# A change to a kernel

A Trainium2 kernel in Tile. Each change is traced through the code before it is run; then its result is given, and at the end why.

## The inputs

From the reference program:

~~~python
D_MODEL = 1024
BATCH = 1
SEQ = 2048
DEPTH = 1
DEC_BATCH = 8
DEC_SEQ = 1
PAST_LEN = 512
PAGE_SIZE = 128
D_MIX = D_MODEL
D_ATT = D_MIX // 2
D_CHK = D_MIX - D_ATT
HEAD_DIM = 64
N_HEADS = D_ATT // HEAD_DIM
CHUNK = 128
CH_GROUP = 128
N_GROUPS = D_CHK // CH_GROUP
Q_BLOCK = 128
EPS = 1e-6
SCALE = HEAD_DIM ** -0.5
SPLIT_IDX = (D_ATT, 2 * D_ATT, 3 * D_ATT, 3 * D_ATT + N_HEADS, 4 * D_ATT + N_HEADS,
             4 * D_ATT + N_HEADS + D_CHK, 4 * D_ATT + N_HEADS + 2 * D_CHK)
D_IN = 4 * D_ATT + N_HEADS + 3 * D_CHK
kernel_name = 'hymba_fox_chunk_gmlp_decode_step'
_drawn_inputs = setup_inputs
def setup_inputs(seed: int = 0) -> dict:
    key = jax.random.key(seed)
    ks = jax.random.split(key, 16)
    f32 = jnp.float32
    n_pages = PAST_LEN // PAGE_SIZE
    n_used = DEC_BATCH * n_pages
    n_phys = n_used + (n_used + 3) // 4
    nrm = jax.random.normal
    x_prompt = nrm(ks[0], (BATCH, SEQ, D_MODEL), f32)
    x_sample = nrm(ks[1], (DEC_BATCH, DEC_SEQ, D_MODEL), f32)
    cache_k = nrm(ks[2], (DEPTH, n_phys, PAGE_SIZE, N_HEADS, HEAD_DIM), f32)
    cache_v = nrm(ks[3], (DEPTH, n_phys, PAGE_SIZE, N_HEADS, HEAD_DIM), f32)
    cache_logf = jax.nn.log_sigmoid(3.0 + nrm(ks[4], (DEPTH, n_phys, PAGE_SIZE, N_HEADS), f32))
    page_table = jax.random.permutation(ks[5], n_phys)[:n_used].reshape(DEC_BATCH, n_pages).astype(jnp.int32)
    g_norm = 1.0 + 0.02 * nrm(ks[6], (DEPTH, D_MODEL), f32)
    w_in = nrm(ks[7], (DEPTH, D_MODEL, D_IN), f32) * D_MODEL ** -0.5
    b_f = 3.0 + 0.5 * nrm(ks[8], (DEPTH, N_HEADS), f32)
    g_q = 1.0 + 0.02 * nrm(ks[9], (DEPTH, HEAD_DIM), f32)
    g_k = 1.0 + 0.02 * nrm(ks[10], (DEPTH, HEAD_DIM), f32)
    g_v = 1.0 + 0.02 * nrm(ks[11], (DEPTH, D_CHK), f32)
    w_s = nrm(ks[12], (DEPTH, N_GROUPS, CHUNK, CHUNK), f32) * CHUNK ** -0.5
    b_s = 1.0 + 0.1 * nrm(ks[13], (DEPTH, N_GROUPS, CHUNK), f32)
    w_out = nrm(ks[14], (DEPTH, D_MIX, D_MODEL), f32) * D_MIX ** -0.5
    return {'x_prompt': x_prompt, 'x_sample': x_sample, 'cache_k': cache_k, 'cache_v': cache_v,
            'cache_logf': cache_logf, 'page_table': page_table, 'g_norm': g_norm, 'w_in': w_in,
            'b_f': b_f, 'g_q': g_q, 'g_k': g_k, 'g_v': g_v, 'w_s': w_s, 'b_s': b_s, 'w_out': w_out}
def setup_inputs(seed=0):
    import zlib
    import numpy as np
    out = dict(_drawn_inputs(seed))
    spreads = {}
    factors = {'cache_logf': 3.08, 'g_norm': 2.721, 'g_q': 25.047, 'g_v': 7.463}
    for name, (base, spread) in spreads.items():
        noise = np.random.default_rng([zlib.crc32(name.encode()), seed]).standard_normal(out[name].shape)
        drawn = base * np.exp(spread * noise) if base else spread * noise
        out[name] = __import__('jax').numpy.asarray(drawn.astype(out[name].dtype))
    for name, factor in factors.items():
        out[name] = (out[name] * factor).astype(out[name].dtype)
    return out
~~~

## The kernel

This version passes the check below. Parts that the changes do not touch are left out, as marked.

~~~python
from contextlib import ExitStack
from itertools import chain
import concourse.bass as bass
import concourse.tile as tile
from concourse import bass_utils, mybir
from concourse.masks import make_identity
from concourse._compat import with_exitstack
F32 = mybir.dt.float32
F32R = mybir.dt.float32r
BF16 = mybir.dt.bfloat16
I32 = mybir.dt.int32
AF = mybir.ActivationFunctionType
ALU = mybir.AluOpType
AX = mybir.AxisListType
PSUM = bass.MemoryType.PSUM
DRAM = bass.MemoryType.DRAM
P = 128
SEQ = 2048
D = 1024
KT = D // P
NT = SEQ // P
NH = 8
HD = 64
NG = 4
EPS = 1e-6
SCALE = HD ** -0.5
BIG = 1e30
DB = 8
NPG = 4
D_IN = 3592
OQ, OK, OV, OF = 0, 512, 1024, 1536
OZA, OU, OGV, OZC = 1544, 2056, 2568, 3080
NCP = 2
FILL = 0.41
FILL7 = 0.42
LAG = 6400.0
AVB = 4
NPAIR = 3
WK = 10
FGAP = 1500.0
NSC = 2
NTP = 3
NAV = 2
KB0 = (0, 4, 12, 24)
QCS = (0, 1, 2, 3)
DSUM = 4
AHEAD = 0.6
QLEAD = 3
PRE = 1.2
DEC = (3300, 10000, 8000, 28000)
DSTART = 2
OAHEAD = 2
KORDER = (4, 5, 6, 7, 0, 1, 2, 3)
WOENG = ('act',)
OFIRST = 1
PAIRS = (14,)
KSTART = 8
PACE = 800.0
SSTART = 10000.0
NBET = 2
GLAG = 2500.0
RLAG = 2800.0
LAG2 = [0.0] * 14 + [1500.0, 6000.0]
TLAG = 1300.0
TLAG0 = 1300.0
ACLAG = 5000.0
@with_exitstack
def hymba_step(ctx, tc, x_prompt, x_sample, cache_k, cache_v, cache_logf, page_table, g_norm, w_in,
# ... lines 69 to 84 left out
    lfs_out = logf_sample[0].rearrange("b s h -> (b s) h")
    gvs_out = gv_sample[0].rearrange("b s g c -> (b s) (g c)")
    ck = cache_k[0].rearrange("n p h d -> n p (h d)")
    cv = cache_v[0].rearrange("n p h d -> n p (h d)")
    clf = cache_logf[0]
    const = ctx.enter_context(tc.tile_pool(name="const", bufs=1))
    big = ctx.enter_context(tc.tile_pool(name="big", bufs=16))
    med = ctx.enter_context(tc.tile_pool(name="med", bufs=11))
    wk = ctx.enter_context(tc.tile_pool(name="wk", bufs=WK))
    sm = ctx.enter_context(tc.tile_pool(name="sm", bufs=12))
    dr = ctx.enter_context(tc.tile_pool(name="dr", bufs=1, space=DRAM))
    cnt = [0]
    def tname(t):
        cnt[0] += 1
        return f"{t}_{cnt[0]}"
    def s8(dt=F32, t="s8"):
        return big.tile([P, 2048], dt, tag="s8", name=tname(t))
    def s4(dt=F32, t="s4"):
        return med.tile([P, D], dt, tag="s4", name=tname(t))
    def raw2():
        return med.tile([P, 512], F32, tag="raw", bufs=3, name=tname("raw"))
    def s2(dt=F32, t="s2"):
        return wk.tile([P, 512], dt, tag="t2", name=tname(t))
    def small(n):
        return sm.tile([P, 8], F32, tag="sm", name=tname("sm"))[:, :n]
    pool_of = {}
    def bank(tag, n=512):
        pool, bufs = pool_of[tag]
        return pool.tile([P, n], F32, tag=tag, bufs=bufs, name=tname(tag))
    class Pe:
        clock = 0.0
        waiting = []
        given = 0
        decode, side, steps = 1e12, 1e12, None
    def pe(ns):
        Pe.clock += ns
    def later(ns, fn):
        Pe.given += 1
        Pe.waiting.append((Pe.clock + ns, Pe.given, fn))
        Pe.waiting.sort(key=lambda w_: w_[:2])
    def pump(all_=False):
        while Pe.waiting and (all_ or Pe.waiting[0][0] <= Pe.clock):
            Pe.waiting.pop(0)[2]()
        if not all_ and Pe.clock >= Pe.side:
            m = next(mgen)
            mdone[0] += m
            Pe.side = Pe.clock + PACE if mdone[0] < AHEAD * MT else 1e12
        if not all_ and Pe.clock >= Pe.decode:
            Pe.decode = Pe.clock + (next(Pe.steps, None) or 1e12)
    def mm(out, lhsT, rhs, start, stop, ns):
        nc.tensor.matmul(out, lhsT, rhs, start=start, stop=stop)
        pe(ns)
    def transpose(out, in_, idn):
        nc.tensor.transpose(out, in_, idn)
        pe(109)
    ctx.enter_context(tc.manual_schedule(engines={mybir.EngineType.PE}))
    zero1 = const.tile([P, 1], F32, name="zero1")
    nc.vector.memset(zero1, 0.0)
    nc.scalar.activation(sm.tile([P, 8], F32, tag="sm", name="junk0")[:, :1], zero1, AF.Square, bias=zero1)
    ident = const.tile([P, P], F32, name="ident")
    make_identity(nc, ident)
    identb = const.tile([P, P], BF16, name="identb")
# ... lines 147 to 151 left out
    maskb = const.tile([P, 2, P], BF16, name="maskb")
# ... lines 153 to 158 left out
    mhalf = const.tile([P, 8], F32, name="mhalf")
    nc.gpsimd.memset(mhalf, -0.5)
    pt_sb = const.tile([1, DB * NPG], I32, name="pt_sb")
    gT = const.tile([P, KT], F32, name="gT")
    nc.scalar.dma_start(gT, g_norm[0].rearrange("(k p) -> p k", p=P), allow_slow_non_contiguous=True)
    gqk = const.tile([P, 2, HD], F32, name="gqk")
    bfb = const.tile([P, NH], F32, name="bfb")
    gvT = const.tile([P, NG], F32, name="gvT")
    bsb = const.tile([P, NG, P], F32, name="bsb")
    w00 = const.tile([DB, NG], F32, name="w00")
    fz_all = const.tile([P, NT, NH], F32, name="fz_all")
    last = const.tile([NH, 4], F32, name="last")
    kbias = const.tile([P, NH, 40], F32, name="kbias")
    qref = const.tile([P, NH, 4], F32, name="qref")
    wst = s4(F32R, "wst").rearrange("s (g t) -> s g t", g=NG)
    hTs = const.tile([P, KT, 40], F32R, name="hTs")
    qk_hi = dr.tile([2 * 512, SEQ], F32, name="qk_hi")
    qk_lo = dr.tile([2 * 512, SEQ], F32, name="qk_lo")
    v_st = dr.tile([SEQ, 512], F32, name="v_st")
    mixT = dr.tile([512, SEQ], F32, name="mixT")
    mT = dr.tile([512, SEQ], F32, name="mT")
    zT = dr.tile([512, SEQ], F32, name="zT")
    aT = dr.tile([512, SEQ], F32, name="aT")
    cT = dr.tile([NH, SEQ], F32, name="cT")
    rT = dr.tile([NH, SEQ], F32, name="rT")
    p_s = dr.tile([DB, D_IN], F32, name="p_s")
    q_s = dr.tile([DB, 512], F32, name="q_s")
    kept = dr.tile([P, 512], F32, name="kept")
    ones_d = dr.tile([2, SEQ], F32, name="ones_d")
    mrow = dr.tile([NH, 2, SEQ], F32, name="mrow")
    lastd = dr.tile([NH, 4], F32, name="lastd")
    tiny = dr.tile([3, DB, NH], F32, name="tiny")
    def rstd_of(ss, n, rows, inv_n):
        r = small(n)[:rows]
        nc.gpsimd.tensor_scalar(r, ss, inv_n, EPS, op0=ALU.mult, op1=ALU.add)
        nc.gpsimd.tensor_tensor(r, r, mhalf[:rows, :n], op=ALU.pow)
        return r
    def split(hi, lo, src, eng):
        if eng == "act":
            nc.scalar.copy(hi, src)
        elif eng == "dve":
            nc.vector.tensor_copy(hi, src)
        else:
            nc.gpsimd.tensor_scalar(hi, src, 1.0, 0.0, op0=ALU.mult, op1=ALU.add)
        nc.vector.tensor_tensor(lo, src, hi.bitcast(F32), op=ALU.subtract)
    def split_weights(hi, lo, src, g, eng):
        if eng == "act":
            nc.scalar.activation(hi, src, AF.Copy, scale=g)
        else:
            nc.gpsimd.tensor_scalar(hi, src, g, 0.0, op0=ALU.mult, op1=ALU.add)
        nc.vector.scalar_tensor_tensor(lo, src, g, hi.bitcast(F32), op0=ALU.mult, op1=ALU.subtract)
    def log_sigmoid(out, z, rows, n, take):
        a, b, c, e = (take(n)[:rows] for _ in range(4))
        nc.vector.tensor_scalar(a, z, -1.0, None, op0=ALU.mult)
        nc.vector.tensor_tensor(a, a, z, op=ALU.min)
        nc.scalar.activation(e, a, AF.Exp, bias=zero1[:rows])
        yield
        nc.vector.tensor_scalar(b, e, 2.0, None, op0=ALU.add)
        nc.vector.reciprocal(b, b)
        yield
        nc.vector.tensor_tensor(b, b, e, op=ALU.mult)
        nc.vector.tensor_tensor(a, b, b, op=ALU.mult)
        yield
        nc.vector.tensor_scalar(c, a, 1.0 / 17.0, None, op0=ALU.mult)
        nc.vector.tensor_scalar(b, b, 2.0, None, op0=ALU.mult)
        for k in range(15, 1, -2):
            nc.vector.scalar_tensor_tensor(c, c, 1.0 / k, a, op0=ALU.add, op1=ALU.mult)
            if k % 4 == 1:
                yield
        nc.vector.scalar_tensor_tensor(c, c, 1.0, b, op0=ALU.add, op1=ALU.mult)
        yield
        nc.vector.scalar_tensor_tensor(out, z, 0.0, c, op0=ALU.min, op1=ALU.subtract)
    def load_unit(segs, raws=None, between=None):
        n = sum(m for _, m in segs)
        out = []
# ... lines 234 to 247 left out
    def norm_tile(xa, xv, rows=P):
        nc.sync.dma_start(xv, xa)
        junk = wk.tile([P, D], BF16, tag="t2", name=tname("junk"))[:rows]
        ss = small(1)[:rows]
        nc.scalar.activation(junk, xv, AF.Square, bias=zero1[:rows], accum_out=ss)
        r = rstd_of(ss, 1, rows, 1.0 / D)
        nc.vector.tensor_scalar(xv, xv, r, None, op0=ALU.mult)
        return xv
    xpair = {}
    def norm_prompt(i):
        if i < NT - 4:
            if i % 2 == 0:
                xpair[i // 2] = s8(t="xp")
            xv = xpair[i // 2][:, (i % 2) * D:(i % 2 + 1) * D]
        else:
            xv = s4(t="xt")
        return norm_tile(x[i * P:(i + 1) * P], xv)
# ... lines 265 to 278 left out
    def turn_sample(hv):
        pt = bank("tp")
        for k in range(KT):
            transpose(pt[:, k * DB:(k + 1) * DB], hv[:, k * P:(k + 1) * P], ident[:DB, :DB])
        p3 = pt[:, :KT * DB].rearrange("p (k t) -> p k t", k=KT)
        nc.vector.memset(hTs.bitcast(F32), 0.0)
        split(hTs[:, :, 0:DB], hTs[:, :, 32:32 + DB], p3, "act")
    def together(*gens):
        gens = list(gens)
        while gens:
            for g in list(gens):
                if next(g, None) is None:
                    gens.remove(g)
                else:
                    pump()
    def tok_products(unit, n, i):
        t = slice((i % 4) * P, (i % 4 + 1) * P)
        po = bank("acc")
        for k in range(KT):
            wh, wl = unit[k]
            hi, lo = (a[:, k % 4, t] for a in hT[i // 4][k // 4])
            mm(po[:, :n], hi, wh, k == 0, False, n * 0.422)
            mm(po[:, :n], hi, wl, False, False, n * 0.422)
            mm(po[:, :n], lo, wh, False, k == KT - 1, n * 0.422)
            yield 1
        return po
# ... lines 305 to 314 left out
        c0 = 0
# ... lines 316 to 318 left out
    def norm_factors(src, n, width, rows=P):
        sq = s2(t="sq")[:rows, :n * width]
        nc.scalar.activation(sq, src, AF.Square, bias=zero1[:rows])
        ss = small(n)[:rows]
        nc.vector.tensor_reduce(ss, sq.rearrange("p (n d) -> p n d", n=n), axis=AX.X, op=ALU.add)
        return rstd_of(ss, n, rows, 1.0 / width)
    def scaled(src, r, n, width, rows=P):
        o = s2(t="nrm")[:rows]
        ov = o[:, :n * width].rearrange("p (n d) -> p n d", n=n)
        nc.vector.tensor_tensor(ov, src.rearrange("p (n d) -> p n d", n=n),
                                r.unsqueeze(2).to_broadcast([rows, n, width]), op=ALU.mult)
        return o, ov
    def mul_g(ov, a, b, gap, width, rows=P):
        nc.vector.tensor_tensor(ov[:, a:b], ov[:, a:b], gap.unsqueeze(1).to_broadcast([rows, b - a, width]),
                                op=ALU.mult)
    def qkv_tile(u, unit, i):
# ... lines 335 to 341 left out
        if m:
            r = norm_factors(po[:, :m * HD], m, HD)
            cols = m * HD
            f0 = hs[0] * HD
            def scale():
                o, ov = scaled(po[:, :m * HD], r, m, HD)
                if nq:
# ... lines 349 to 353 left out
                def turn():
                    pt = bank("tp")
                    for j in range(m // 2):
                        transpose(pt[:, j * P:(j + 1) * P], o[:, j * P:(j + 1) * P], ident)
                    hi, lo = s2(F32R, "qkh")[:, :cols], s2(F32R, "qkl")[:, :cols]
                    split(hi, lo, pt[:, :cols], "act")
                    for src, dst in ((hi, qk_hi), (lo, qk_lo)):
                        nc.sync.dma_start(dst[f0:f0 + cols, t0:t0 + P].rearrange("(j p) t -> p j t", p=P),
                                          src.rearrange("p (j t) -> p j t", t=P).bitcast(F32))
# ... lines 363 to 373 left out
    def gv_tile(unit, i):
        po = yield from tok_products(unit, 512, i)
        r = norm_factors(po, NG, P)
        hi, lo = s2(F32R, "gvh"), s2(F32R, "gvl")
        def scale():
            o, _ = scaled(po, r, NG, P)
            split(hi, lo, o, "act")
# ... lines 381 to 398 left out
    def feat_steps(po, unit, f0, cp):
        for k in range(KT):
            wh, wl = unit[k]
            a, b = wh[:, f0:f0 + P], wl[:, f0:f0 + P]
            hi, lo = (t[:, k % 4] for t in hT[cp][k // 4])
            mm(po, a, hi, k == 0, False, 216)
            mm(po, a, lo, False, False, 216)
            mm(po, b, hi, False, k == KT - 1, 216)
            yield 648
    def twice_silu(po):
        th, sz = s2(t="th"), s2(t="sz")
        nc.scalar.activation(th, po, AF.Tanh, bias=zero1, scale=0.5)
        nc.vector.scalar_tensor_tensor(sz, th, 1.0, po, op0=ALU.add, op1=ALU.mult)
        return sz
    def cols_of(t, f, cp):
        return t[f * P:(f + 1) * P, cp * 512:(cp + 1) * 512]
    def u_steps(unit, f0, f, cp, tag, mx):
        nc.sync.dma_start(mx, cols_of(mixT, f, cp))
        po = bank(tag)
        yield from feat_steps(po, unit, f0, cp)
        nc.vector.scalar_tensor_tensor(mx, mx, 0.5, po, op0=ALU.mult, op1=ALU.mult)
    def zc_steps(unit, f0, f, cp, tag, mx):
        po = bank(tag)
        yield from feat_steps(po, unit, f0, cp)
        sz = twice_silu(po)
        nc.gpsimd.tensor_tensor(mx, mx, sz, op=ALU.mult)
        nc.sync.dma_start(cols_of(mT, f, cp), mx)
    def za_steps(unit, f0, f, cp, tag):
        po = bank(tag)
        yield from feat_steps(po, unit, f0, cp)
        nc.sync.dma_start(cols_of(zT, f, cp), twice_silu(po))
    def gates():
        css = []
        on = s2(t="on")[:8]
        nc.vector.memset(on, 1.0)
        nc.sync.dma_start(ones_d.rearrange("r (n t) -> (r n) t", n=4), on)
        ones8 = s2(t="ones8")[:NH]
        nc.vector.memset(ones8, 1.0)
        lf = s2(t="lf")[:, :NT * NH]
        lf3 = lf.rearrange("p (n h) -> p n h", h=NH)
        steps = log_sigmoid(lf, fz_all.rearrange("p n h -> p (n h)"), P, NT * NH, lambda n: s2(t="lsig")[:, :n])
        def step():
            if next(steps, 1) is None:
                later(GLAG, step)
            else:
                nc.sync.dma_start(lf_out.rearrange("(n p) h -> p n h", p=P), lf3, allow_slow_non_contiguous=True)
                later(3000, turn)
        def turn():
            for b in range(4):
                pt = bank("tp")
                for j in range(4):
                    transpose(pt[:NH, j * P:(j + 1) * P], lf3[:, 4 * b + j], ident)
                lT, cs = s2(t="lT")[:NH], s2(t="cs")[:NH]
                nc.scalar.copy(lT, pt[:NH])
                nc.vector.tensor_tensor_scan(cs, ones8, lT, 0.0 if b == 0 else last[:, b - 1:b],
                                             op0=ALU.mult, op1=ALU.add)
                nc.vector.tensor_copy(last[:, b:b + 1], cs[:, 511:512])
                nc.sync.dma_start(cT[:, b * 512:(b + 1) * 512], cs)
                css.append(cs)
            later(8000, turn_back)
        def turn_back():
            nc.sync.dma_start(lastd, last)
            nc.vector.memset(qref, 0.0)
            nc.sync.dma_start(qref[:, :, 1:4], lastd[:, 0:3].partition_broadcast(P),
                              allow_slow_non_contiguous=True)
            pt = bank("tp")
            for n in range(NT):
                transpose(pt[:, n * NH:(n + 1) * NH], css[n // 4][:, (n % 4) * P:(n % 4 + 1) * P], ident[:NH, :NH])
            cK = pt[:, :NT * NH].rearrange("p (n h) -> p h n", h=NH)
            for c in range(4):
                o, n = KB0[c], 4 * c + 4
                nc.vector.tensor_tensor(kbias[:, :, o:o + n], qref[:, :, c:c + 1].to_broadcast([P, NH, n]),
                                        cK[:, :, :n], op=ALU.subtract)
        later(GLAG, step)
    B = DB
    BH = DB * NH
    am_s = dr.tile([B, D], F32, name="am_s")
    z_s = dr.tile([B, 512], F32, name="z_s")
    o_s = dr.tile([B, NPG, NH * 576], F32, name="o_s")
    def silu2(z):
        th = s2(t="th")[:B]
        nc.scalar.activation(th, z, AF.Tanh, bias=zero1[:B], scale=0.5)
        nc.vector.scalar_tensor_tensor(th, th, 1.0, z, op0=ALU.add, op1=ALU.mult)
        return th
    def from_ps(o, n=512):
        t = s2(t="ps")[:B, :n]
        nc.sync.dma_start(t, p_s[:, o:o + n])
        return t
    def decode_gate():
        gvp = from_ps(OGV)
        gvn, _ = scaled(gvp, norm_factors(gvp, NG, P, rows=B), NG, P, rows=B)
        gvb = s2(t="gvb")[:B]
        nc.sync.dma_start(gvb, g_v[0].partition_broadcast(B))
        nc.vector.tensor_tensor(gvn, gvn, gvb, op=ALU.mult)
        nc.sync.dma_start(gvs_out, gvn)
        m2 = s2(t="m2")[:B]
        m3 = m2.rearrange("p (g c) -> p g c", g=NG)
        nc.vector.tensor_tensor(m3, gvn.rearrange("p (g c) -> p g c", g=NG),
                                w00.unsqueeze(2).to_broadcast([B, NG, P]), op=ALU.mult)
        nc.vector.tensor_tensor(m3, m3, bsb[:B, :, 0:1].to_broadcast([B, NG, P]), op=ALU.add)
        nc.vector.scalar_tensor_tensor(m2, m2, 0.5, from_ps(OU), op0=ALU.mult, op1=ALU.mult)
        nc.vector.tensor_tensor(m2, m2, silu2(from_ps(OZC)), op=ALU.mult)
        nc.sync.dma_start(am_s[:, 512:], m2)
        nc.sync.dma_start(z_s, silu2(from_ps(OZA)))
# ... lines 503 to 533 left out
    def page_loads(b, gs, jobs):
        prev = dmas.pop(0)
        for g in gs:
            at = pt_sb[0:1, b * NPG + g:b * NPG + g + 1]
            with (tc.issue_after(prev.ins) if prev is not None else ExitStack()):
                reg = nc.sync.value_load(at, min_val=0, max_val=n_phys - 1)
            for src, dst in jobs:
                ins = nc.sync.dma_start(dst(g), src[bass.ds(reg, 1)].rearrange("o p f -> (o p) f"))
        dmas.append(ins)
    def gates_and_scores(t):
        return (t[:, i * NPG * BH:(i + 1) * NPG * BH].rearrange("p (n m) -> p n m", n=NPG) for i in range(2))
    def decode_scores():
        keep = s2(t="keep")
        lfp, sc = gates_and_scores(keep)
        for b in range(B):
            hs = slice(b * NH, (b + 1) * NH)
            qb = s2(t="qb")
            nc.sync.dma_start(qb, q_s[b].partition_broadcast(P))
            for g in range(NPG):
                kb = s2(t="kb")
                page_loads(b, (g,), [(ck, lambda g: kb), (clf, lambda g: lfp[:, g, hs])])
                nc.gpsimd.tensor_tensor(kb, kb, qb, op=ALU.mult)
                nc.vector.tensor_reduce(sc[:, g, hs], kb.rearrange("p (n d) -> p n d", n=NH), axis=AX.X, op=ALU.add)
                yield DEC[0]
        nc.sync.dma_start(kept, keep)
    def decode_attention():
        keep = s8(t="keep")
        nc.sync.dma_start(keep[:, :512], kept)
        lfp, sc = gates_and_scores(keep)
        prT = keep[:, 512:896].rearrange("p (n m) -> p n m", n=NPG)
        nc.vector.memset(prT[:, :, BH:], 0.0)
        yield 5000
        one, lfT, cc = (s2(t=t)[:BH] for t in ("one", "lfT", "cc"))
        nc.vector.memset(one, 1.0)
        pt = bank("tp")
        for g in range(NPG):
            transpose(pt[:BH, g * P:(g + 1) * P], lfp[:, g], ident)
        nc.scalar.copy(lfT, pt[:BH])
        nc.vector.tensor_tensor_scan(cc, one, lfT, 0.0, op0=ALU.mult, op1=ALU.add)
        pt = bank("tp")
        for g in range(NPG):
            transpose(pt[:BH, g * P:(g + 1) * P], sc[:, g], ident)
        lg = s2(t="lg")[:BH]
        nc.vector.tensor_tensor(lg, cc, pt[:BH], op=ALU.add)
        own = small(8)[:BH]
        nc.sync.dma_start(own[:, 0:1], tiny[0].rearrange("b (h o) -> (b h) o", o=1))
        nc.sync.dma_start(own[:, 1:2], tiny[1].rearrange("b (h o) -> (b h) o", o=1))
        nc.vector.tensor_tensor(own[:, 0:1], own[:, 0:1], own[:, 1:2], op=ALU.add)
        nc.vector.tensor_tensor(own[:, 0:1], own[:, 0:1], cc[:, 511:512], op=ALU.add)
        nc.vector.tensor_reduce(own[:, 2:3], lg, axis=AX.X, op=ALU.min)
        nc.vector.tensor_tensor(own[:, 2:3], own[:, 2:3], own[:, 0:1], op=ALU.min)
        nc.scalar.activation(lg, lg, AF.Exp, bias=own[:, 2:3], scale=-1.0, accum_out=own[:, 3:4])
        nc.scalar.activation(own[:, 4:5], own[:, 0:1], AF.Exp, bias=own[:, 2:3], scale=-1.0)
        nc.vector.tensor_tensor(own[:, 5:6], own[:, 3:4], own[:, 4:5], op=ALU.add)
        nc.vector.reciprocal(own[:, 6:7], own[:, 5:6])
        nc.vector.tensor_scalar(lg, lg, own[:, 6:7], None, op0=ALU.mult)
        nc.vector.tensor_tensor(own[:, 7:8], own[:, 4:5], own[:, 6:7], op=ALU.mult)
        nc.sync.dma_start(tiny[2].rearrange("b (h o) -> (b h) o", o=1), own[:, 7:8])
        yield DEC[1]
        pt = bank("tp")
        for g in range(NPG):
            transpose(pt[:, g * BH:(g + 1) * BH], lg[:, g * P:(g + 1) * P], ident[:BH, :BH])
        nc.scalar.copy(prT[:, :, :BH], pt[:, :NPG * BH].rearrange("p (n m) -> p n m", n=NPG))
        for b in range(B):
            hs = slice(b * NH, (b + 1) * NH)
            vb = s8(t="vb").rearrange("p (g f) -> p g f", g=NPG)
            page_loads(b, range(NPG), [(cv, lambda g: vb[:, g])])
            def summed(b=b, vb=vb):
                po = bank("tp")
                for g in range(NPG):
                    mm(po[g * 32:(g + 1) * 32], prT[:, g, b * NH:b * NH + 32], vb[:, g], True, True, 216)
                t = s2(t="ob")
                nc.scalar.copy(t, po)
                for g in range(NPG):
                    nc.sync.dma_start(o_s[b, g, :NH * 512].rearrange("(n f) -> n f", n=NH), t[g * 32:g * 32 + NH])
            later(DEC[3], summed)
            yield DEC[2]
    def decode_out():
        am = s4(t="am")[:B]
        a2 = am[:, :512]
        nc.sync.dma_start(am[:, 512:], am_s[:, 512:])
        prs = small(NH)[:B]
        nc.sync.dma_start(prs, tiny[2])
        nc.vector.tensor_tensor(a2.rearrange("p (n d) -> p n d", n=NH),
# ... lines 618 to 628 left out
        pt = bank("tp")
# ... lines 630 to 650 left out
    def fill_weights(o):
        hi, lo = (s4(F32R, t).rearrange("p (k f) -> p k f", k=KT) for t in ("fh", "fl"))
        for half in range(2):
            raw = raw2().rearrange("p (k f) -> p k f", k=4)
            nc.sync.dma_start(raw, w[half * 512:(half + 1) * 512, o:o + P].rearrange("(k p) f -> p k f", p=P))
            for k in range(4):
                kk = 4 * half + k
                nc.gpsimd.tensor_scalar(raw[:, k], raw[:, k], gT[:, kk:kk + 1], 0.0, op0=ALU.mult, op1=ALU.add)
            sl = slice(4 * half, 4 * half + 4)
            nc.gpsimd.tensor_scalar(hi[:, sl], raw, 1.0, 0.0, op0=ALU.mult, op1=ALU.add)
            nc.gpsimd.tensor_tensor(lo[:, sl], raw, hi[:, sl].bitcast(F32), op=ALU.subtract)
        return [(hi[:, k], lo[:, k]) for k in range(KT)]
    def filler():
# ... lines 664 to 683 left out
        for cp in range(NCP, 4):
            mx = s2(t="mxu")
            yield from u_steps(units[0], 0, f, cp, "fl", mx)
            yield 0
            yield from zc_steps(units[1], 0, f, cp, "fl", mx)
            if cp == 3:
                break
            yield 0
            while "k2" not in heads.get(NH - 1, {}):
                yield -1
            load_out_weights(0)
    def fillers():
        yield from filler()
        load_out_weights(1)
        yield from out_tiles()
    fgen = fillers()
    debt, hold = [0.0], [0.0]
    def fill(ns):
        debt[0] += ns
        while debt[0] > 0 and Pe.clock >= hold[0]:
            got = next(fgen, None)
            if got is None or got < 0:
                debt[0] = 0.0
                return
            if got == 0:
                hold[0] = Pe.clock + FGAP
            debt[0] -= got
    def load_keys(h):
        k1, nb = s8(F32R, "k1"), s8(t="nb")
        b = 512 + h * HD
        nc.sync.dma_start(k1[:HD].bitcast(F32), qk_hi[b:b + HD])
        nc.sync.dma_start(k1[HD:].bitcast(F32), qk_lo[b:b + HD])
        nc.sync.dma_start(nb, cT[h].partition_broadcast(P))
        return dict(h=h, k1=k1, nb=nb)
    def load_values(hd):
        k2 = s8(F32R, "k2")
        h = hd["h"]
        b = 512 + h * HD
        nc.sync.dma_start(k2[:HD].bitcast(F32), qk_hi[b:b + HD])
        nc.sync.dma_start(k2[HD:HD + 2].bitcast(F32), ones_d)
        if h % 2 == 0:
            vst = s8(t="vst").rearrange("p (n e) -> p n e", e=P)
            nc.sync.dma_start(vst, v_st[:, h * HD:(h + 2) * HD].rearrange("(n p) e -> p n e", p=P))
            hd["vp"] = vst
        else:
            hd["vp"] = heads[h - 1]["vp"]
        hd.update(k2=k2, vst=hd["vp"][:, :, (h % 2) * HD:(h % 2 + 1) * HD])
    def pieces(nk):
        n = (nk + 511) // 512
        if nk % n == 0 and (nk // n) % 2 == 0 and nk // n >= 256:
            return [(a * (nk // n), nk // n) for a in range(n)]
        return [(a * 512, min(512, nk - a * 512)) for a in range(n)]
    def load_queries(h, c):
        while (h, c) not in shifted:
            if next(mgen, None) is None:
                pump(all_=True)
        t = s4(F32R, "q2")
        a, cs = h * HD, slice(c * 512, (c + 1) * 512)
        nc.sync.dma_start(t[:HD, :512].bitcast(F32), qk_hi[a:a + HD, cs])
        nc.sync.dma_start(t[HD:, :512].bitcast(F32), qk_hi[a:a + HD, cs])
        nc.sync.dma_start(t[:HD, 512:].bitcast(F32), qk_lo[a:a + HD, cs])
        nc.sync.dma_start(t[HD:HD + 2, 512:].bitcast(F32), mrow[h, :, cs])
        return t
    def load_hi(h, c):
        t = s4(F32R, "q1")
        a, cs = h * HD, slice(c * 1024, (c + 1) * 1024)
        nc.sync.dma_start(t[:HD].bitcast(F32), qk_hi[a:a + HD, cs])
        nc.sync.dma_start(t[HD:].bitcast(F32), qk_hi[a:a + HD, cs])
        return t
    def maxima(hd):
        h = hd["h"]
        mn = sm.tile([P, NT], F32, tag="mn", bufs=2, name=tname("mn"))
        nxt = load_hi(h, 0)
        for c in range(2):
            q = nxt
            if c == 0:
                nxt = load_hi(h, 1)
            for i in range(8 * c, 8 * c + 8):
                part = small(4)
                cut = pieces((i + 1) * P)
                for n, (c0, m) in enumerate(cut):
                    sp = bank("tp")[:, :m]
                    end = n == len(cut) - 1
                    mm(sp, q[:, (i % 8) * P:(i % 8 + 1) * P], hd["k1"][:, c0:c0 + m], True, not end, max(m, 256) * 0.422)
                    if end:
                        mm(sp[:, m - P:], identb, maskb[:, 0], False, True, 56)
                    nc.vector.tensor_tensor_reduce(out=sp, in0=sp, in1=hd["nb"][:, c0:c0 + m], scale=1.0,
                                                   scalar=(3.0e38 if n == 0 else part[:, n - 1:n]),
                                                   op0=ALU.add, op1=ALU.min,
                                                   accum_out=mn[:, i:i + 1] if end else part[:, n:n + 1])
                    yield m * 0.422
                if i % 4 == 3:
                    shifts(h, i // 4, mn)
    shifted = set()
    def shifts(h, c, mn):
        mx = sm.tile([P, 2, 4], F32R, tag="mx", bufs=2, name=tname("mx"))
        m4 = mn[:, 4 * c:4 * c + 4]
        md = small(4)
        nc.vector.tensor_scalar(md, m4, -1.0, qref[:, h, c:c + 1], op0=ALU.mult, op1=ALU.add)
        nc.vector.tensor_copy(mx[:, 0], md)
        nc.vector.tensor_tensor(mx[:, 1], md, mx[:, 0].bitcast(F32), op=ALU.subtract)
        def turn():
            shifted.add((h, c))
            pt = bank("tp")
            transpose(pt[:8, :P], mx.rearrange("p r n -> p (r n)").bitcast(F32), ident)
            t = s2(t="mt")[:8, :P]
            nc.scalar.copy(t, pt[:8, :P])
            for r in range(2):
                nc.sync.dma_start(mrow[h, r, c * 512:(c + 1) * 512].rearrange("(n p) -> n p", p=P), t[4 * r:4 * r + 4])
        later(1500, turn)
    avq = []
    def run_av(keep):
        while len(avq) > keep:
            avq.pop(0)()
    due = {}
    nt = [0]
    qload = {}
    def flush(slot, fn=None):
        if slot in due and fn in (None, due[slot]):
            due.pop(slot)()
    def values(hd):
        h = hd["h"]
        for at, c in enumerate(QCS):
            q = qload.pop((h, c))
            acc = accs[at % 2]
            st = {}
            for kt in range(4 * c + 4):
                if kt == 4 * c + 4 - QLEAD:
                    to = (h, QCS[at + 1]) if at < 3 else (h + 1, QCS[0])
                    if to[0] < NH:
                        qload[to] = load_queries(*to)
                n0 = max(0, kt - 4 * c) * P
                ns = max(512 - n0, 256) * 0.422
                sp = bank("sc")
                ks = slice(kt * P, (kt + 1) * P)
                mm(sp[:, n0:], hd["k1"][:, ks], q[:, n0:512], True, False, ns)
                if kt >= 4 * c:
                    mm(sp[:, n0:n0 + P], identb, maskb[:, 1], False, False, 56)
                mm(sp[:, n0:], hd["k2"][:HD + 2, ks], q[:HD + 2, 512 + n0:], False, True, ns)
                if kt == 0:
                    flush(at % 2)
                p = ring[nt[0] % len(ring)]
                nt[0] += 1
                nc.scalar.activation(p[:, n0:], sp[:, n0:], AF.Exp, bias=kbias[:, h, KB0[c] + kt:KB0[c] + kt + 1], scale=-1.0)
                if kt == 0:
                    p0 = p
                elif kt == 1:
                    if n0:
                        nc.gpsimd.memset(p[:, :n0], 0.0)
                        n0 = 0
                    nc.gpsimd.tensor_tensor(acc, p0, p, op=ALU.add)
                else:
                    eng = nc.vector if kt % DSUM == DSUM - 1 else nc.gpsimd
                    eng.tensor_tensor(acc[:, n0:], acc[:, n0:], p[:, n0:], op=ALU.add)
                def step(kt=kt, p=p, n0=n0, acc=acc, c=c, st=st, at=at):
                    if kt == 0:
                        st["av"] = bank("av")
                    av, fin = st["av"], kt == 4 * c + 3
                    e = kt % 2
                    mm(av[e * HD:(e + 1) * HD, n0:], hd["vst"][:, kt], p[:, n0:], kt < 2, kt >= 4 * c + 2,
                       (512 - n0) * 0.844)
                    if fin:
                        t = s2(t="at")
# ... lines 847 to 849 left out
                        def add_up():
                            pt = bank("tp")
                            for j in range(4):
                                transpose(pt[:, j * P:(j + 1) * P], acc[:, j * P:(j + 1) * P], ident)
                            rs = small(4)
                            nc.vector.tensor_reduce(rs, pt.rearrange("p (j k) -> p j k", j=4), axis=AX.X, op=ALU.add)
                            nc.vector.reciprocal(rs, rs)
                            def done():
                                pt = bank("tp")
                                transpose(pt[:4, :P], rs, ident)
                                t = s2(t="rt")[:4, :P]
                                nc.scalar.copy(t, pt[:4, :P])
                                nc.sync.dma_start(rT[h, c * 512:(c + 1) * 512].rearrange("(n p) -> n p", p=P), t)
                                if h == NH - 1:
                                    finished[0] += 1
                                    for i in range(OFIRST if finished[0] == 1 else 0):
                                        prepare(i)
                            later(2000, done)
                        due[at % 2] = add_up
                        later(ACLAG, lambda: flush(at % 2, add_up))
                avq.append(step)
                c0 = Pe.clock
                if kt % AVB == AVB - 1:
                    run_av(AVB)
                yield 2 * ns + Pe.clock - c0
    MT = 17408 * 0.422
    VT = 17408 * 0.422 * 4
    heads = {}
    def all_maxima():
        for h in range(NH):
            yield from maxima(heads[h])
            if h + 1 < NH:
                load_values(heads[h + 1])
    wo_hl = {}
    def load_out_weights(f):
        for n, k in enumerate(KORDER):
            if n % 2 == 0:
                t = s8(F32R, "wo")
            hi, lo = (t[:, (2 * (n % 2) + r) * 512:(2 * (n % 2) + r + 1) * 512] for r in range(2))
            raw = raw2()
            nc.sync.dma_start(raw, wo[k * P:(k + 1) * P, f * 512:(f + 1) * 512])
            split(hi, lo, raw, WOENG[n % len(WOENG)])
            wo_hl[k, f] = hi, lo
    def rows_of(t, t0):
        return t[:, t0:t0 + P].rearrange("(k p) t -> p k t", p=P)
# ... lines 895 to 898 left out
        m4, r4 = (s2(t=t).rearrange("p (k t) -> p k t", k=4) for t in ("m4", "r4"))
# ... lines 900 to 912 left out
    def out_products(i, hi, lo, tags):
        xy = s4(t="xy")
        nc.sync.dma_start(xy, x[i * P:(i + 1) * P])
        for f in range(2):
# ... lines 917 to 925 left out
            if i == NT - 1:
                nc.scalar.dma_start(y[i * P:(i + 1) * P, fs], xy[:, fs])
        if i < NT - 1:
            nc.scalar.dma_start(y[i * P:(i + 1) * P], xy)
    finished = [0]
    ins = {}
    def prepare(i):
        if i < NT and i not in ins and finished[0] > i // 4:
            ins[i] = out_inputs(i)
    last_phase = [False]
    def out_tiles():
        am = gs = None
        for i in range(NT):
            prepare(i)
            while i not in ins :
                yield -1
                prepare(i)
            for n in range(1, OAHEAD + 1):
                prepare(i + n)
            if i == DSTART:
                Pe.decode, Pe.steps = Pe.clock, decode_attention()
                decode_gate()
            if i == 13:
                for _ in Pe.steps:
                    pass
                pump(all_=True)
                am = decode_out()
            if i == 14:
# ... lines 954 to 956 left out
            if i == 14:
                next(gs, None)
    mgen = all_maxima()
    mdone = [0.0]
    SEGS = [[(0, 384)], [(384, 384)], [(768, 384)], [(1152, 392)],
            [(OGV, 512)], [(OU, 256), (OZC, 256)], [(OU + 256, 256), (OZC + 256, 256)], [(OZA, 512)]]
    WID = [sum(m for _, m in s) for s in SEGS]
    order = [3, 0, 1, 2, 4, 5, 6, 7]
    with ExitStack() as p1:
        psa = p1.enter_context(tc.tile_pool(name="psa", bufs=2, space=PSUM, reuse_waits="tile"))
        pool_of.update(acc=(psa, 4), tp=(psa, 2), pm=(psa, 2))
# ... lines 968 to 987 left out
        def mix_weights():
            wsp = bank("tp")
            for g in range(NG):
                transpose(wsp[:, g * P:(g + 1) * P], wsr[:, g * P:(g + 1) * P], ident)
            wsp3 = wsp.rearrange("s (g t) -> s g t", g=NG)
            split(wst[:, :, :P], wst[:, :, P:], wsp3, "act")
# ... lines 994 to 1045 left out
    psb = ctx.enter_context(tc.tile_pool(name="psb", bufs=1, space=PSUM, reuse_waits="tile"))
    pool_of.update(sc=(psb, NSC), tp=(psb, NTP), av=(psb, NAV), fl=(psb, 1))
    ring = []
    for t in [s8(t="p")] + [s4(t="p") for _ in range(NPAIR)]:
        ring += [t[:, a:a + 512] for a in range(0, t.shape[1], 512)]
    accs = [s2(t="acc") for _ in range(2)]
    Pe.side = 1e12
    while mdone[0] < AHEAD * MT:
        c = next(mgen)
        mdone[0] += c
        fill(c * PRE)
        pump()
    qload[0, QCS[0]] = load_queries(0, QCS[0])
    for h in range(NH):
        if h + 1 < NH:
            heads[h + 1] = load_keys(h + 1)
        vdone = 0.0
        for c in values(heads[h]):
            vdone += c
            fill(c * (FILL if h < NH - 1 else FILL7))
            pump()
            while mdone[0] / MT < min(h + vdone / VT + AHEAD, NH):
                m = next(mgen, None)
                if m is None:
                    mdone[0] = NH * MT
                    break
                mdone[0] += m
                fill(m * (FILL if h < NH - 1 else FILL7))
                pump()
    run_av(0)
    pump(all_=True)
    hold[0] = 0.0
    last_phase[0] = True
    for _ in fgen:
        pump()
_INS = ['x_prompt', 'x_sample', 'cache_k', 'cache_v', 'cache_logf', 'page_table', 'g_norm', 'w_in',
        'b_f', 'g_q', 'g_k', 'g_v', 'w_s', 'b_s', 'w_out']
_OUTS = [((1, 2048, 1024), 'float32'), ((8, 1, 1024), 'float32'), ((1, 1, 2048, 8, 64), 'float32'),
         ((1, 1, 2048, 8, 64), 'float32'), ((1, 1, 2048, 8), 'float32'), ((1, 8, 1, 8, 64), 'float32'),
         ((1, 8, 1, 8, 64), 'float32'), ((1, 8, 1, 8), 'float32'), ((1, 8, 1, 4, 128), 'float32')]
def kernel(**inputs):
# ... lines 1087 to 1093 left out
    for name in _INS:
        a = _np.ascontiguousarray(inputs[name])
        arrays[f"in_{name}_dram"] = a
        args.append(nc.dram_tensor(f"in_{name}_dram", a.shape, _mybir.dt.from_np(a.dtype), kind="ExternalInput").ap())
    for i, (shape, dtype) in enumerate(_OUTS):
        dt = _mybir.dt.from_np(_np.dtype(dtype))
        args.append(nc.dram_tensor(f"out_{i}_dram", shape, dt, kind="ExternalOutput").ap())
# ... lines 1101 to 1105 left out
~~~

## The check

Each version is built for the chip and then run in the instruction-level simulator with its race detector on. The run must end, and the outputs must be finite and agree with the reference within bounds. A version can fail by a data race, a semaphore race, a deadlock, NaN or inf, wrong values, a read of memory that it has not written, or a refusal by the build. The simulator fills memory that was never written with NaN and refuses most reads of bytes that still belong to an earlier tile. Tile gives a tile its slot at its first write; tiles of one tag take their slots in the order in which the code first writes them, while other ready work may be reordered; a deadlock over slots is found when the kernel is built. The race detector takes semaphore waits and drains, with what follows from them, as order. Queue order serves between TensorE's matmuls and transposes, except in the row-tile case below; on another engine it does not order a compute instruction's write after an earlier compute instruction's read, whatever the distance. It also counts as data races, when nothing orders them, two engines on one PSUM bank and 32-partition quadrant, reads included; two matmuls from different row tiles of one tiling mode into one bank and quadrant; and two Pool instructions in which different Q7 cores both read or both write the same 16 partitions, the cores being counted from each operand's start partition. A wait on an engine's compute instruction covers its earlier compute instructions. Most reads of SBUF or PSUM bytes last written under another tensor's name are refused, padding included.

## Change 1, to the kernel above

~~~diff
--- before.py
+++ after.py
@@ -34,21 +34,20 @@
 FILL = 0.41
 FILL7 = 0.42
 LAG = 6400.0
-AVB = 4
+AVB = 8
 NPAIR = 3
 WK = 10
 FGAP = 1500.0
 NSC = 2
 NTP = 3
 NAV = 2
-KB0 = (0, 4, 12, 24)
 QCS = (0, 1, 2, 3)
 DSUM = 4
 AHEAD = 0.6
 QLEAD = 3
 PRE = 1.2
-DEC = (3300, 10000, 8000, 28000)
-DSTART = 2
+DEC = (3300, 15000, 26000, 14000)
+DSTART = 22
 OAHEAD = 2
 KORDER = (4, 5, 6, 7, 0, 1, 2, 3)
 WOENG = ('act',)
@@ -56,6 +55,7 @@
 PAIRS = (14,)
 KSTART = 8
 PACE = 800.0
+NBIG = {"s8": 15, "vb": 2}
 SSTART = 10000.0
 NBET = 2
 GLAG = 2500.0
@@ -88,7 +88,7 @@
     cv = cache_v[0].rearrange("n p h d -> n p (h d)")
     clf = cache_logf[0]
     const = ctx.enter_context(tc.tile_pool(name="const", bufs=1))
-    big = ctx.enter_context(tc.tile_pool(name="big", bufs=16))
+    big = ctx.enter_context(tc.tile_pool(name="big", bufs=1))
     med = ctx.enter_context(tc.tile_pool(name="med", bufs=11))
     wk = ctx.enter_context(tc.tile_pool(name="wk", bufs=WK))
     sm = ctx.enter_context(tc.tile_pool(name="sm", bufs=12))
@@ -97,8 +97,8 @@
     def tname(t):
         cnt[0] += 1
         return f"{t}_{cnt[0]}"
-    def s8(dt=F32, t="s8"):
-        return big.tile([P, 2048], dt, tag="s8", name=tname(t))
+    def s8(dt=F32, t="s8", tag="s8"):
+        return big.tile([P, 2048], dt, tag=tag, bufs=NBIG[tag], name=tname(t))
     def s4(dt=F32, t="s4"):
         return med.tile([P, D], dt, tag="s4", name=tname(t))
     def raw2():
@@ -168,8 +168,6 @@
     w00 = const.tile([DB, NG], F32, name="w00")
     fz_all = const.tile([P, NT, NH], F32, name="fz_all")
     last = const.tile([NH, 4], F32, name="last")
-    kbias = const.tile([P, NH, 40], F32, name="kbias")
-    qref = const.tile([P, NH, 4], F32, name="qref")
     wst = s4(F32R, "wst").rearrange("s (g t) -> s g t", g=NG)
     hTs = const.tile([P, KT, 40], F32R, name="hTs")
     qk_hi = dr.tile([2 * 512, SEQ], F32, name="qk_hi")
@@ -179,14 +177,12 @@
     mT = dr.tile([512, SEQ], F32, name="mT")
     zT = dr.tile([512, SEQ], F32, name="zT")
     aT = dr.tile([512, SEQ], F32, name="aT")
-    cT = dr.tile([NH, SEQ], F32, name="cT")
+    kx = dr.tile([NH, 4, SEQ], F32, name="kx")
     rT = dr.tile([NH, SEQ], F32, name="rT")
     p_s = dr.tile([DB, D_IN], F32, name="p_s")
     q_s = dr.tile([DB, 512], F32, name="q_s")
     kept = dr.tile([P, 512], F32, name="kept")
-    ones_d = dr.tile([2, SEQ], F32, name="ones_d")
     mrow = dr.tile([NH, 2, SEQ], F32, name="mrow")
-    lastd = dr.tile([NH, 4], F32, name="lastd")
     tiny = dr.tile([3, DB, NH], F32, name="tiny")
     def rstd_of(ss, n, rows, inv_n):
         r = small(n)[:rows]
@@ -428,12 +424,11 @@
         yield from feat_steps(po, unit, f0, cp)
         nc.sync.dma_start(cols_of(zT, f, cp), twice_silu(po))
     def gates():
-        css = []
-        on = s2(t="on")[:8]
-        nc.vector.memset(on, 1.0)
-        nc.sync.dma_start(ones_d.rearrange("r (n t) -> (r n) t", n=4), on)
         ones8 = s2(t="ones8")[:NH]
         nc.vector.memset(ones8, 1.0)
+        for r in range(2, 4):
+            for b in range(4):
+                nc.sync.dma_start(kx[:, r, b * 512:(b + 1) * 512], ones8)
         lf = s2(t="lf")[:, :NT * NH]
         lf3 = lf.rearrange("p (n h) -> p n h", h=NH)
         steps = log_sigmoid(lf, fz_all.rearrange("p n h -> p (n h)"), P, NT * NH, lambda n: s2(t="lsig")[:, :n])
@@ -453,22 +448,10 @@
                 nc.vector.tensor_tensor_scan(cs, ones8, lT, 0.0 if b == 0 else last[:, b - 1:b],
                                              op0=ALU.mult, op1=ALU.add)
                 nc.vector.tensor_copy(last[:, b:b + 1], cs[:, 511:512])
-                nc.sync.dma_start(cT[:, b * 512:(b + 1) * 512], cs)
-                css.append(cs)
-            later(8000, turn_back)
-        def turn_back():
-            nc.sync.dma_start(lastd, last)
-            nc.vector.memset(qref, 0.0)
-            nc.sync.dma_start(qref[:, :, 1:4], lastd[:, 0:3].partition_broadcast(P),
-                              allow_slow_non_contiguous=True)
-            pt = bank("tp")
-            for n in range(NT):
-                transpose(pt[:, n * NH:(n + 1) * NH], css[n // 4][:, (n % 4) * P:(n % 4 + 1) * P], ident[:NH, :NH])
-            cK = pt[:, :NT * NH].rearrange("p (n h) -> p h n", h=NH)
-            for c in range(4):
-                o, n = KB0[c], 4 * c + 4
-                nc.vector.tensor_tensor(kbias[:, :, o:o + n], qref[:, :, c:c + 1].to_broadcast([P, NH, n]),
-                                        cK[:, :, :n], op=ALU.subtract)
+                ch, cl = s2(F32R, "ch")[:NH], s2(F32R, "cl")[:NH]
+                split(ch, cl, cs, "act")
+                for r, t in enumerate((ch, cl)):
+                    nc.sync.dma_start(kx[:, r, b * 512:(b + 1) * 512], t.bitcast(F32))
         later(GLAG, step)
     B = DB
     BH = DB * NH
@@ -557,7 +540,7 @@
                 yield DEC[0]
         nc.sync.dma_start(kept, keep)
     def decode_attention():
-        keep = s8(t="keep")
+        keep = s8(t="keep", tag="vb")
         nc.sync.dma_start(keep[:, :512], kept)
         lfp, sc = gates_and_scores(keep)
         prT = keep[:, 512:896].rearrange("p (n m) -> p n m", n=NPG)
@@ -596,7 +579,7 @@
         nc.scalar.copy(prT[:, :, :BH], pt[:, :NPG * BH].rearrange("p (n m) -> p n m", n=NPG))
         for b in range(B):
             hs = slice(b * NH, (b + 1) * NH)
-            vb = s8(t="vb").rearrange("p (g f) -> p g f", g=NPG)
+            vb = s8(t="vb", tag="vb").rearrange("p (g f) -> p g f", g=NPG)
             page_loads(b, range(NPG), [(cv, lambda g: vb[:, g])])
             def summed(b=b, vb=vb):
                 po = bank("tp")
@@ -689,7 +672,7 @@
             if cp == 3:
                 break
             yield 0
-            while "k2" not in heads.get(NH - 1, {}):
+            while "k1" not in heads.get(NH - 1, {}):
                 yield -1
             load_out_weights(0)
     def fillers():
@@ -709,25 +692,24 @@
                 hold[0] = Pe.clock + FGAP
             debt[0] -= got
     def load_keys(h):
-        k1, nb = s8(F32R, "k1"), s8(t="nb")
+        k2 = s8(F32R, "k2")
+        b = 512 + h * HD
+        nc.sync.dma_start(k2[:HD].bitcast(F32), qk_hi[b:b + HD])
+        nc.sync.dma_start(k2[HD:HD + 4].bitcast(F32), kx[h])
+        return dict(h=h, k2=k2)
+    def load_values(hd):
+        k1 = s8(F32R, "k1")
+        h = hd["h"]
         b = 512 + h * HD
         nc.sync.dma_start(k1[:HD].bitcast(F32), qk_hi[b:b + HD])
         nc.sync.dma_start(k1[HD:].bitcast(F32), qk_lo[b:b + HD])
-        nc.sync.dma_start(nb, cT[h].partition_broadcast(P))
-        return dict(h=h, k1=k1, nb=nb)
-    def load_values(hd):
-        k2 = s8(F32R, "k2")
-        h = hd["h"]
-        b = 512 + h * HD
-        nc.sync.dma_start(k2[:HD].bitcast(F32), qk_hi[b:b + HD])
-        nc.sync.dma_start(k2[HD:HD + 2].bitcast(F32), ones_d)
         if h % 2 == 0:
             vst = s8(t="vst").rearrange("p (n e) -> p n e", e=P)
             nc.sync.dma_start(vst, v_st[:, h * HD:(h + 2) * HD].rearrange("(n p) e -> p n e", p=P))
             hd["vp"] = vst
         else:
             hd["vp"] = heads[h - 1]["vp"]
-        hd.update(k2=k2, vst=hd["vp"][:, :, (h % 2) * HD:(h % 2 + 1) * HD])
+        hd.update(k1=k1, vst=hd["vp"][:, :, (h % 2) * HD:(h % 2 + 1) * HD])
     def pieces(nk):
         n = (nk + 511) // 512
         if nk % n == 0 and (nk // n) % 2 == 0 and nk // n >= 256:
@@ -742,46 +724,47 @@
         nc.sync.dma_start(t[:HD, :512].bitcast(F32), qk_hi[a:a + HD, cs])
         nc.sync.dma_start(t[HD:, :512].bitcast(F32), qk_hi[a:a + HD, cs])
         nc.sync.dma_start(t[:HD, 512:].bitcast(F32), qk_lo[a:a + HD, cs])
-        nc.sync.dma_start(t[HD:HD + 2, 512:].bitcast(F32), mrow[h, :, cs])
+        nc.sync.dma_start(t[HD:HD + 2, 512:].bitcast(F32), kx[h, 2:4, cs])
+        nc.sync.dma_start(t[HD + 2:HD + 4, 512:].bitcast(F32), mrow[h, :, cs])
         return t
     def load_hi(h, c):
         t = s4(F32R, "q1")
         a, cs = h * HD, slice(c * 1024, (c + 1) * 1024)
         nc.sync.dma_start(t[:HD].bitcast(F32), qk_hi[a:a + HD, cs])
-        nc.sync.dma_start(t[HD:].bitcast(F32), qk_hi[a:a + HD, cs])
+        nc.sync.dma_start(t[HD:HD + 2].bitcast(F32), kx[h, 2:4, cs])
         return t
     def maxima(hd):
         h = hd["h"]
-        mn = sm.tile([P, NT], F32, tag="mn", bufs=2, name=tname("mn"))
         nxt = load_hi(h, 0)
         for c in range(2):
             q = nxt
             if c == 0:
                 nxt = load_hi(h, 1)
             for i in range(8 * c, 8 * c + 8):
-                part = small(4)
                 cut = pieces((i + 1) * P)
+                if i % 4 == 0:
+                    part = sm.tile([P, 4, len(cut)], F32, tag="mn", bufs=3, name=tname("mn"))
                 for n, (c0, m) in enumerate(cut):
                     sp = bank("tp")[:, :m]
                     end = n == len(cut) - 1
-                    mm(sp, q[:, (i % 8) * P:(i % 8 + 1) * P], hd["k1"][:, c0:c0 + m], True, not end, max(m, 256) * 0.422)
+                    mm(sp, q[:HD + 2, (i % 8) * P:(i % 8 + 1) * P], hd["k2"][:HD + 2, c0:c0 + m], True, not end,
+                       max(m, 256) * 0.422)
                     if end:
                         mm(sp[:, m - P:], identb, maskb[:, 0], False, True, 56)
-                    nc.vector.tensor_tensor_reduce(out=sp, in0=sp, in1=hd["nb"][:, c0:c0 + m], scale=1.0,
-                                                   scalar=(3.0e38 if n == 0 else part[:, n - 1:n]),
-                                                   op0=ALU.add, op1=ALU.min,
-                                                   accum_out=mn[:, i:i + 1] if end else part[:, n:n + 1])
+                    nc.vector.tensor_reduce(part[:, i % 4, n:n + 1], sp, axis=AX.X, op=ALU.min)
                     yield m * 0.422
                 if i % 4 == 3:
-                    shifts(h, i // 4, mn)
+                    shifts(h, i // 4, part)
     shifted = set()
-    def shifts(h, c, mn):
+    def shifts(h, c, part):
         mx = sm.tile([P, 2, 4], F32R, tag="mx", bufs=2, name=tname("mx"))
-        m4 = mn[:, 4 * c:4 * c + 4]
-        md = small(4)
-        nc.vector.tensor_scalar(md, m4, -1.0, qref[:, h, c:c + 1], op0=ALU.mult, op1=ALU.add)
-        nc.vector.tensor_copy(mx[:, 0], md)
-        nc.vector.tensor_tensor(mx[:, 1], md, mx[:, 0].bitcast(F32), op=ALU.subtract)
+        if c:
+            m4 = small(4)
+            nc.vector.tensor_reduce(m4, part, axis=AX.X, op=ALU.min)
+        else:
+            m4 = part[:, :, 0]
+        nc.vector.tensor_scalar(mx[:, 0], m4, -1.0, None, op0=ALU.mult)
+        nc.vector.scalar_tensor_tensor(mx[:, 1], m4, -1.0, mx[:, 0].bitcast(F32), op0=ALU.mult, op1=ALU.subtract)
         def turn():
             shifted.add((h, c))
             pt = bank("tp")
@@ -819,12 +802,12 @@
                 mm(sp[:, n0:], hd["k1"][:, ks], q[:, n0:512], True, False, ns)
                 if kt >= 4 * c:
                     mm(sp[:, n0:n0 + P], identb, maskb[:, 1], False, False, 56)
-                mm(sp[:, n0:], hd["k2"][:HD + 2, ks], q[:HD + 2, 512 + n0:], False, True, ns)
+                mm(sp[:, n0:], hd["k2"][:HD + 4, ks], q[:HD + 4, 512 + n0:], False, True, ns)
                 if kt == 0:
                     flush(at % 2)
                 p = ring[nt[0] % len(ring)]
                 nt[0] += 1
-                nc.scalar.activation(p[:, n0:], sp[:, n0:], AF.Exp, bias=kbias[:, h, KB0[c] + kt:KB0[c] + kt + 1], scale=-1.0)
+                nc.scalar.activation(p[:, n0:], sp[:, n0:], AF.Exp, bias=zero1, scale=-1.0)
                 if kt == 0:
                     p0 = p
                 elif kt == 1:
@@ -868,10 +851,9 @@
                         due[at % 2] = add_up
                         later(ACLAG, lambda: flush(at % 2, add_up))
                 avq.append(step)
-                c0 = Pe.clock
-                if kt % AVB == AVB - 1:
-                    run_av(AVB)
-                yield 2 * ns + Pe.clock - c0
+                if kt % AVB == AVB - 1 or kt == 4 * c + 3:
+                    run_av(0)
+                yield 2 * ns + (512 - n0) * 0.844
     MT = 17408 * 0.422
     VT = 17408 * 0.422 * 4
     heads = {}
@@ -942,9 +924,6 @@
                 prepare(i)
             for n in range(1, OAHEAD + 1):
                 prepare(i + n)
-            if i == DSTART:
-                Pe.decode, Pe.steps = Pe.clock, decode_attention()
-                decode_gate()
             if i == 13:
                 for _ in Pe.steps:
                     pass
@@ -1060,6 +1039,10 @@
         if h + 1 < NH:
             heads[h + 1] = load_keys(h + 1)
         vdone = 0.0
+        if h == DSTART - 1:
+            decode_gate()
+        if h == DSTART:
+            Pe.decode, Pe.steps = Pe.clock, decode_attention()
         for c in values(heads[h]):
             vdone += c
             fill(c * (FILL if h < NH - 1 else FILL7))
~~~

### Trace

1. The hunks, in order.
- Constants: `AVB` 4 to 8, `KB0` removed, `DEC` retuned, `DSTART` 2 to 22, and `NBIG = {"s8": 15, "vb": 2}` added.
- Pool `big`: the count moves to per-tag `bufs`; `s8` takes a tag.
- `kbias`, `qref`, `cT`, `ones_d` and `lastd` go; DRAM tile `kx` [8, 4, 2048] arrives.
- `gates`: the ones go to `kx` rows 2 and 3, the split cumulative sum to rows 0 and 1; `turn_back` goes.
- `decode_attention`: `keep` and `vb` use tag "vb".
- `filler` waits for "k1" in place of "k2".
- `load_keys` and `load_values` exchange k1 and k2; `nb` goes.
- `load_queries`, `load_hi`, `maxima` and `shifts` use 66 or 68 contraction rows and a plain min reduce.
- `values`: bias `zero1`, and `run_av(0)` every 8 tiles and at a block's end.
- `out_tiles` loses its decode start; the head loop gains `if h == DSTART - 1: decode_gate()` and `if h == DSTART: Pe.decode, Pe.steps = ...`.

2. `kx`: are all rows written before they are read? `nc.sync.dma_start(kx[:, r, b * 512:(b + 1) * 512], ones8)` runs for r = 2, 3 and b = 0..3, [8, 512] each, so 4 x 512 covers 2048 columns. `turn` writes rows 0 (`ch`) and 1 (`cl`) for the same four blocks. `load_keys` reads `kx[h]`, four rows, into k2[64:68]. It took `cT` before, and `cT` was written at the same place in `turn`; the call for head 0 stands in left-out lines. The ones are emitted at the start of `gates`, ahead of `turn`. Coverage of the bytes is complete.

3. Do the contraction rows match? k2 rows 64..67 are ch, cl, 1, 1. q2's second half has rows 64, 65 = `kx[h, 2:4, cs]` = 1, 1 and rows 66, 67 = `mrow`. The product adds ch + cl + m_hi + m_lo, as wanted. In `maxima`, `q[:HD + 2]` and `hd["k2"][:HD + 2, ...]` use 66 rows, and `load_hi` writes exactly rows 0..65 of both halves. Rows 66 and up of q1 stay unwritten but are never read. Shapes agree.

4. Signs and shift: `mx[:, 0]` = -min, `mx[:, 1]` = -min - hi, so sp minus its approximate minimum enters Exp with scale -1.0. The previous `kbias` only re-referenced c by a per-block constant, which the softmax ignores. The maximum now omits k's low part, a small error in a shift that cancels between numerator and sum. Values hold.

5. `part` [P, 4, len(cut)]: is `len(cut)` constant over four tiles? i = 0..3 gives widths 128..512, one piece. i = 4..7 gives 640..1024, two pieces. i = 8..11 gives 1152..1536, three, and i = 12..15 gives 1664..2048, four. Each column is written by `tensor_reduce(part[:, i % 4, n:n + 1], sp, ...)`. For c = 0, `part[:, :, 0]` is [P, 4]. The VectorE reads one PSUM input, which the Trainium skill permits. Closed.

6. Ring and AV queue: `ring` has 4 + 3 x 2 = 10 slices. The queue holds at most 8 steps: at kt = 7 it is emptied, at kt = 15 again; for c = 0 and c = 2 the end condition at kt = 3 and 11 empties it. A slice is rewritten 10 tiles later, after its step was emitted. `st["av"]` is taken at kt = 0's step. No reuse ahead of its reader.

7. Slots of "s8": per head k1, k2 and half a `vst`, less than before because `nb` is gone. Near the end k1 and k2 of two heads, a vst or two, the ring tile and 4 `wo` tiles for f = 0 fit in 15. "k1" now enters a head's dict in `load_values`, the same moment as "k2" did, so the filler's wait has the same meaning. Nothing found.

8. Decode start: does either new condition ever hold? The loop is `for h in range(NH)` with NH = 8, so h = 0..7. `h == DSTART - 1` asks for 21; `h == DSTART` asks for 22. First trip h = 0: neither. Middle trip h = 4: neither. Last trip h = 7: neither. The old test in `out_tiles`, `if i == DSTART`, is deleted, and it too would not reach 22 with NT = 16. So `decode_gate()` and `decode_attention()` are never called.

9. Could something else run them? The removed lines held the only printed start. `Pe.steps` begins as None; the start of `decode_scores` lies in left-out lines, and these did not change. A second call there of `decode_attention` would have run the same job twice in the passing version, so no basis for it exists.

10. What follows: at i == 13, `for _ in Pe.steps: pass` meets the exhausted score generator (or None if none was set). Then `am = decode_out()` runs. Its printed loads are `nc.sync.dma_start(am[:, 512:], am_s[:, 512:])` and `nc.sync.dma_start(prs, tiny[2])`. The writer of `am_s[:, 512:]` is `decode_gate`; the writer of `tiny[2]` is `decode_attention`, at `own[:, 7:8]`. Neither was traced. `z_s` and `o_s` also have no printed writer left. The first read is of a DRAM tile with no write at all, so it holds no data of its own. Also `gvs_out` stays unwritten. Parts of `decode_out` are left out but come after the read of `am_s`.

11. Weighing: the rewritten attention path of steps 2 to 7 closes. The decode half is certain on any schedule: `decode_out` reads `am_s` and `tiny[2]` that nothing writes. NaN in the sample output and the unwritten `gv_sample` would only come later, and a None iteration would be a build stop if the scores did not set `Pe.steps`. The forecast is a read of memory never written.

Verdict before the run: it reads memory that it has not written, or goes out of bounds (chance of passing: 3 in 100).

### Result

The version deadlocked.

~~~text
DeadlockException: Deadlock detected!
Tile raw_162_1019 (needed by I-1020, InstDMACopy from kernel.py::236) is waiting for a slot of tag 'raw' of pool 'med' (bufs=3); all of that tag's slots are held by raw_157_1005, raw_158_1009, raw_161_1015.
Tile hl_133_848 (needed by I-862, InstTensorTensor from kernel.py::199) is waiting for a slot of tag 's8' of pool 'big' (bufs=15); all of that tag's slots are held by hh_130_845, hh_132_847, hh_14_154, hh_16_156, hh_60_404, hh_62_406, hh_95_630, hh_97_632, hl_131_846, hl_15_155, hl_17_157, hl_61_405, hl_63_407, hl_96_631, hl_98_633.
Tile wh_155_1003 (needed by I-1011, InstTensorScalarPtr from kernel.py::204) is waiting for a slot of tag 's4' of pool 'med' (bufs=11); all of that tag's slots are held by wh_10_143, wh_12_151, wh_20_177, wh_22_185, wl_11_144, wl_13_152, wl_21_178, wl_23_186, wst_3_110, xt_137_883, xt_145_936.
If the tiles on a line above must be live at the same time, raise bufs= for their tag or give some of them another tag.
  line 1084, in kernel: with _tile.TileContext(nc, schedule_with_timeline_sim=True) as tc:
~~~

## Trying a fix

The 's8' line names 15 holders: seven `hl` tiles and eight `hh` tiles. The waiting `hl_133` is the sixteenth. `hT` is indexed by four column blocks and two halves, each a hi/lo pair, so 16 tiles must be live together. `NBIG` offers 15, as two of the 17 slots sit under "vb", idle until decode attention. The 'raw' and 's4' lines likely follow: `xt_137` and `xt_145` cannot be turned into `hT`. A repair has to supply 16 slots. Sixteen plus two would add 16 KiB per partition to the passing version's 128 KiB, so 14 plus 2 is chosen, with the first block's `hh_14` and `hl_15` borrowing "vb". Separately, `DSTART = 22` is never met by h in 0..7 (step 8); 3 starts the decode within the heads.

~~~diff
--- before.py
+++ after.py
@@ -48,5 +48,5 @@
 PRE = 1.2
 DEC = (3300, 15000, 26000, 14000)
-DSTART = 22
+DSTART = 3
 OAHEAD = 2
 KORDER = (4, 5, 6, 7, 0, 1, 2, 3)
@@ -56,5 +56,5 @@
 KSTART = 8
 PACE = 800.0
-NBIG = {"s8": 15, "vb": 2}
+NBIG = {"s8": 14, "vb": 2}
 SSTART = 10000.0
 NBET = 2
@@ -99,4 +99,6 @@
         return f"{t}_{cnt[0]}"
     def s8(dt=F32, t="s8", tag="s8"):
+        if t in ("hh", "hl") and cnt[0] < 15:
+            tag = "vb"
         return big.tile([P, 2048], dt, tag=tag, bufs=NBIG[tag], name=tname(t))
     def s4(dt=F32, t="s4"):
~~~

Fourteen s8 and two vb slots hold all 16 `hT` tiles, in the 128 KiB that fitted before. The two borrowed slots are likely free long before `keep`. In the head phase eight `hT` tiles, the ring, four key tiles and one vst make 14; a second vst waits for the old head without blocking PE. The risks are that wait, decode tiles competing for wk and "tp" slots, and scores not finished by head 3, whose start is left out. Chance of passing: 66 in 100.

The patched version passed the check.

The pass bears out that all 16 `hT` tiles need a slot: moving two to "vb" cures the deadlock. It also makes the first later tiles under "vb", `keep` among them, wait for the last use of those two. It gives up one "s8" slot, so a second `vst` may load later. The test `cnt[0] < 15` rests on a left-out call and the message's names. `DSTART = 3` was not tested alone, nor were 15 slots with one tile borrowed. The patched version was not run on a chip.

## Why change 1 failed

A tile waits until a slot of its tag is free, as the message says; a slot under another tag does not help. Before the change `bufs=16` on the one tag protected these lines, with no slot to spare.

The second fault has its own rule: a DRAM tile must be written before it is read. `decode_out` reads `am_s` and `tiny[2]`, whose printed writers are `decode_gate` and `decode_attention`, so both have to be started before `decode_out` runs, in this version at a head that the loop reaches.

On a chip. The build stops while the instructions are being ordered, so no program exists and nothing reaches a chip.

The trace in hindsight. Step 7 went wrong: "Slots of "s8": per head k1, k2 and half a `vst`, less than before". It counted only the attention phase. The first phase was never counted, although `for a in hT[i // 4][k // 4]` is printed and shows how many tiles it keeps.

Steps 8 to 10 named a second fault, that no printed line starts the decode half. That reading of the loop stands, but the build stopped before it could show, and no run tested it alone. The patched version mends it as well. Step 11's ranking was wrong: a slot deadlock found while building comes before any read in the simulator.

Step 4 also misdescribed `kbias`. It held `qref` minus `cK`, so it carried each key's cumulative gate and not only a per-block constant. Its conclusion does not depend on this, since rows `ch` and `cl` of k2 now carry that term.

To carry over. When a change lowers `bufs` of a shared tag or moves tiles to another tag, count the tiles live at once in every phase that uses the tag, not only the phase being rewritten. Where the old count equals a phase's full demand, as 16 does here, one slot fewer can close a cycle.
